# A change to a kernel

A Trainium2 kernel in Tile. Each change is traced through the code before it is run; then its result is given, and at the end why.

## The inputs

From the reference program:

~~~python
D_MODEL = 1024
BATCH = 1
SEQ = 512
DEPTH = 2
N_MIXERS = 2
N_RWKV_LAYERS = (DEPTH + 1) // 2
N_GMLP_LAYERS = DEPTH // 2
N_MEM = 256
RWKV_HEAD = 64
RWKV_HEADS = D_MODEL // RWKV_HEAD
LORA_DECAY = 64
LORA_AAA = 64
LORA_GATE = 160
GN_EPS = 64e-5
GMLP_CHUNK = 128
GMLP_WIDTH = 2 * D_MODEL
GMLP_GROUP_DIM = 128
GMLP_GROUPS = GMLP_WIDTH // GMLP_GROUP_DIM
XATTN_HEADS = 4
XATTN_HEAD_DIM = D_MODEL // XATTN_HEADS
D_FF = 2816
RMS_EPS = 1e-6
kernel_name = "rwkv7_gmlp_interleaved_macaron_memxattn"
~~~

The reference program's inputs, by name, type and shape:

~~~text
x: float32 [1, 512, 1024]
mem: float32 [1, 256, 1024]
mem_norm: float32 [1024]
mem_w_kv: float32 [1024, 2048]
ffn1_norm: float32 [2, 1024]
ffn1_w_in: float32 [2, 1024, 5632]
ffn1_w_out: float32 [2, 2816, 1024]
mix_norm: float32 [2, 1024]
xattn_norm: float32 [2, 1024]
xattn_wq: float32 [2, 1024, 1024]
xattn_wo: float32 [2, 1024, 1024]
ffn2_norm: float32 [2, 1024]
ffn2_w_in: float32 [2, 1024, 5632]
ffn2_w_out: float32 [2, 2816, 1024]
rwkv_mu: float32 [1, 6, 1024]
rwkv_w_rkv: float32 [1, 1024, 3072]
rwkv_w0: float32 [1, 1024]
rwkv_w1: float32 [1, 1024, 64]
rwkv_w2: float32 [1, 64, 1024]
rwkv_a0: float32 [1, 1024]
rwkv_a1: float32 [1, 1024, 64]
rwkv_a2: float32 [1, 64, 1024]
rwkv_g1: float32 [1, 1024, 160]
rwkv_g2: float32 [1, 160, 1024]
rwkv_k_k: float32 [1, 1024]
rwkv_k_a: float32 [1, 1024]
rwkv_r_k: float32 [1, 16, 64]
rwkv_ln_w: float32 [1, 1024]
rwkv_ln_b: float32 [1, 1024]
rwkv_w_o: float32 [1, 1024, 1024]
gmlp_w_uv: float32 [1, 1024, 4096]
gmlp_v_norm: float32 [1, 2048]
gmlp_w_s: float32 [1, 16, 128, 128]
gmlp_b_s: float32 [1, 16, 128]
gmlp_w_o: float32 [1, 2048, 1024]
final_norm: float32 [1024]
~~~

## The kernel

This version passes the check below. Parts that the changes do not touch are left out, as marked.

~~~python
import math
from contextlib import ExitStack
import numpy as np
import concourse.bass as bass
import concourse.tile as tile
from concourse import mybir
F32 = mybir.dt.float32
F32R = mybir.dt.float32r
AF = mybir.ActivationFunctionType
ALU = mybir.AluOpType
PSUM = bass.MemoryType.PSUM
DRAM = bass.MemoryType.DRAM
P = 128
C = 1024
T = 512
NT = T // P
KC = C // P
NF = 22
NMEM = 256
N_L1 = KC * 288
HID = 2048
CH = 64
NCH = T // CH
RMS_EPS = 1e-6
GN_EPS = 64e-5
DECAY = math.exp(-0.5)
MU, W0, A0, KK, KA, RK, VN = 0, 6, 7, 8, 9, 10, 11
NCOL = 13
I_ID, I_MA, I_M32, I_IND, I_SEL = 0, 128, 256, 288, 512
NCON = 640
FFN_GROUPS = (range(0, 6), range(6, 14), range(14, 22))
class Trunk:
    def __init__(self, ctx, tc, ins, out, plan):
# ... lines 34 to 38 left out
        self.const = ctx.enter_context(tc.tile_pool(name="const", bufs=1))
        self.dram = ctx.enter_context(tc.tile_pool(name="dram", bufs=1, space=DRAM))
        self.small = ctx.enter_context(tc.tile_pool(name="small", bufs=2))
        self.con = self.const.tile([P, NCON], F32, name="con")
        nc.sync.dma_start(self.con, ins["consts"])
        self.cols = self.const.tile([P, NCOL, KC], F32, name="cols")
        nc.sync.dma_start(self.cols, ins["cols"])
        self.mhalf = self.const.tile([P, 32], F32, name="mhalf")
        nc.gpsimd.memset(self.mhalf, -0.5)
        self.ident = self.con[:, I_ID : I_ID + P]
        self.kv_scr = [self.dram.tile([P, 1024], F32, name=f"kv_scr{h}") for h in range(4)]
        self.m_scr = self.dram.tile([2, P, 1024], F32, name="m_scr")
        self.mem_todo = True
        self.x_scr = self.dram.tile([NT, P, C], F32, name="x_scr")
    def pool(self, stack, name, bufs, side=None, space=None):
        kw = dict(name=name, bufs=bufs, reuse_waits="tile")
        if side:
            kw["side"] = side
        if space:
            kw["space"] = space
        return stack.enter_context(self.tc.tile_pool(**kw))
    def open_w(self, stack, raw, split):
        self.wraw = self.pool(stack, "wraw", raw)
        self.wspl = self.pool(stack, "wspl", split)
    def open_main(self, stack):
        self.psp = self.pool(stack, "psp", 8, space=PSUM)
        self.open_w(stack, 3, 5)
        self.xp = self.pool(stack, "xp", 1)
        self.actp = self.pool(stack, "actp", 2)
        self.t2 = self.pool(stack, "t2", 2)
        self.tA = self.pool(stack, "tA", 2)
        self.gp = self.pool(stack, "gp", 1)
    def psum(self):
        return self.psp.tile([P, 512], F32, tag="ps", name="ps")
    def act_tile(self, name):
        hi = self.actp.tile([P, KC, T], F32R, tag="a_hi", name=name + "_hi")
        lo = self.actp.tile([P, KC, T], F32R, tag="a_lo", name=name + "_lo")
        return hi, lo
    def split(self, hi, lo, src, eng=None):
        self.nc.scalar.copy(hi, src)
        for i in range(0, hi.shape[-1], 512) if eng is self.nc.gpsimd else ():
            s = slice(i, i + 512)
            eng.tensor_tensor(lo[:, s], src[:, s], hi[:, s].bitcast(F32), ALU.subtract)
        if eng is not self.nc.gpsimd:
            self.nc.vector.tensor_tensor(lo, src, hi.bitcast(F32), ALU.subtract)
    def wload(self, src, n=1024, eng=None):
        raw = self.wraw.tile([P, n], F32, tag="raw", name="wraw")
        self.nc.sync.dma_start(raw, src)
        hi = self.wspl.tile([P, n], F32R, tag="whi", name="whi")
        lo = self.wspl.tile([P, n], F32R, tag="wlo", name="wlo")
        self.split(hi, lo, raw, eng)
        return hi, lo
    def mm3(self, ps, l, r, start, stop):
        mm = self.nc.tensor.matmul
        mm(ps, l[0], r[0], start=start, stop=False)
        mm(ps, l[0], r[1], start=False, stop=False)
        mm(ps, l[1], r[0], start=False, stop=stop)
    def gemm_a(self, ps, w, act, n0=0, n1=T, nk=KC):
        for k in range(nk):
            self.mm3(
                ps[:, n0:n1],
                [q[:, k * P : (k + 1) * P] for q in w],
                [q[:, k, n0:n1] for q in act],
                k == 0,
                k == nk - 1,
            )
    def gemm_b(self, act, src, nch, evac, nt=NT, nbs=2, stag=0, lead=0, first=None):
        nk = 2 * nch
        for nb in range(nbs):
            ps = [self.psum() for _ in range(nt)]
            st = stag if nb == nbs - 1 else nch if lead and nb == 0 else 0
            def step(t, ch, w):
                for a in range(2):
                    k = 2 * ch + a
                    self.mm3(
                        ps[t],
                        [q[:, k, t * P : (t + 1) * P] for q in act],
                        [q[:, a * 512 : (a + 1) * 512] for q in w],
                        k == 0,
                        k == nk - 1,
                    )
# ... lines 120 to 123 left out
            ws = [self.wload(src(nb, ch)) for ch in range(nch - st, nch)]
            if first and nb == 0:
                first()
            for t in range(nt):
                for i, w in enumerate(ws):
                    step(t, nch - st + i, w)
                if self.defer and st and (nb or t >= lead - 1 or not lead):
                    self.flush(1)
                evac(t, nb, ps[t])
    def bcast_row(self, pool, row, n, tag):
        t = pool.tile([P, n], F32, tag=tag, name=tag)
        self.nc.scalar.dma_start(t, row.partition_broadcast(P))
        return t
    def sumsq(self, src, n, eps, prev=None):
        nc = self.nc
        for i in range(0, src.shape[-1], 512):
            junk = self.t2.tile([P, 512], F32, tag="t2b", name="junk")
            ss = self.small.tile([P, 1], F32, tag="ss", bufs=4, name="ss")
            nc.scalar.activation(junk, src[:, i : i + 512], AF.Square, accum_out=ss)
            ms = self.small.tile([P, 1], F32, tag="ms", bufs=8, name="ms")
            nc.vector.tensor_scalar(ms, ss, 1.0 / n, eps if prev is None else prev, ALU.mult, ALU.add)
            prev = ms
        return prev
    def rsqrt(self, ms):
        rs = self.small.tile([P, 1], F32, tag="rs", bufs=4, name="rs")
        self.nc.gpsimd.tensor_tensor(rs, ms, self.mhalf[:, 0:1], ALU.pow)
        return rs
    def rstd(self, src, n, eps):
        return self.rsqrt(self.sumsq(src, n, eps))
    def norm_t(self, src, gain, dst, ms=None, xn=None):
        nc = self.nc
        ms = self.sumsq(src, C, RMS_EPS) if ms is None else self.sumsq(src[:, 512:], C, RMS_EPS, ms)
        rs = self.rsqrt(ms)
        xn = self.tA.tile([P, 1024], F32, tag="xn", name="xn") if xn is None else xn
# ... lines 158 to 160 left out
        def transposes():
            for h in range(2):
                ps = self.psum()
                for j in range(4):
                    k = 4 * h + j
                    nc.tensor.transpose(ps[:, j * P : (j + 1) * P], xn[:, k * P : (k + 1) * P], self.ident)
                dst(h, ps.rearrange("p (k t) -> p k t", k=4))
        return transposes
    def norm_into(self, act, t, src, gain, ms=None):
        def dst(h, ps):
            sl = (slice(None), slice(4 * h, 4 * h + 4), slice(t * P, (t + 1) * P))
            self.split(act[0][sl], act[1][sl], ps)
        return self.norm_t(src, gain, dst, ms)
    def load_x(self, src):
        self.x = self.xp.tile([P, NT, C], F32, tag="x", name="x")
        for t in range(NT):
            self.nc.sync.dma_start(self.x[:, t, :], src[t])
    def begin(self, i):
# ... lines 179 to 185 left out
        if kind == "rwkv":
            self.hT = self.r1.tile([P, KC, T + 1], F32, tag="h", name="hT")
            self.nc.gpsimd.memset(self.hT[:, :, 0:1], 0.0)
            self.pre = self.r1.tile([P, N_L1 + 2 * C], F32, tag="L", name="pre")
            self.nc.scalar.dma_start(self.pre[:, :N_L1], self.ins["lora_1"])
        else:
            self.nT = self.act_tile("nT")
    def norm_next(self, i, t, ms=None):
# ... lines 194 to 196 left out
        if kind == "final":
            ms = self.sumsq(src, C, RMS_EPS) if ms is None else self.sumsq(src[:, 512:], C, RMS_EPS, ms)
            rs = self.rsqrt(ms)
            y = self.tA.tile([P, 1024], F32, tag="xn", name="y")
# ... lines 201 to 205 left out
        elif kind == "rwkv":
            nc.sync.dma_start(self.x_scr[t], src)
            def dst(h, ps):
                nc.scalar.copy(self.hT[:, 4 * h : 4 * h + 4, 1 + t * P : 1 + (t + 1) * P], ps)
            o = N_L1 + (t % 2) * C
            return self.norm_t(src, self.gain, dst, ms, self.pre[:, o : o + C])
        else:
            return self.norm_into(self.nT, t, src, self.gain, ms)
    def add_x(self, scale, final, nxt):
        def evac(t, nb, ps):
            xs = self.x[:, t, nb * 512 : (nb + 1) * 512]
            if scale == 1.0:
                self.nc.vector.tensor_tensor(xs, ps, xs, ALU.add)
            else:
                self.nc.vector.scalar_tensor_tensor(xs, ps, scale, xs, ALU.mult, ALU.add)
            if final and nb == 0:
                if t == 0:
                    self.begin(nxt)
                mss[t] = self.sumsq(xs, C, RMS_EPS)
            if final and nb == 1:
                self.defer.append(self.norm_next(nxt, t, mss[t]))
        mss = {}
        return evac
    def flush(self, n=None):
        for _ in range(len(self.defer) if n is None else n):
            self.defer.pop(0)()
    def ffn(self, l, which, nxt):
# ... lines 233 to 236 left out
        def finish(hT, j, pg, pu):
            s = self.t2.tile([P, T], F32, tag="t2a", name="silu")
            nc.scalar.activation(s, pg, AF.Silu)
            h = self.t2.tile([P, T], F32, tag="t2b", name="h")
            nc.vector.tensor_tensor(h, pu, s, ALU.mult)
            self.split(hT[0][:, j, :], hT[1][:, j, :], h)
        for gi, fs in enumerate(FFN_GROUPS):
# ... lines 244 to 257 left out
            for j in range(j0, len(fs)):
# ... lines 259 to 262 left out
                finish(hT, j, pg, pu)
                if gi == 0 and j == 3 and self.mem_todo:
                    self.mem_prep()
                elif gi == 1 and j == 1:
                    self.flush()
            last = gi == len(FFN_GROUPS) - 1
            c0 = fs[0] // 2
            self.gemm_b(
# ... lines 271 to 273 left out
                self.add_x(0.5, last, nxt),
                stag=len(fs) // 2 if last else 0,
            )
    def mem_prep(self):
        nc = self.nc
        self.mem_todo = False
        gain = self.tA.tile([P, C], F32, tag="xn", name="mgain")
        nc.scalar.dma_start(gain, self.ins["mem_norm"].partition_broadcast(P))
        for t in range(2):
            m = self.tA.tile([P, C], F32, tag="m", name="m")
            nc.scalar.dma_start(m, self.ins["mem"][t * P : (t + 1) * P, :])
            def dst(h, ps, t=t):
                o = self.t2.tile([P, 4, P], F32, tag="t2a", name="mo")
                nc.scalar.copy(o, ps)
                d = self.m_scr[h].rearrange("p (k t) -> p k t", k=4)
                nc.scalar.dma_start(d[:, :, t * P : (t + 1) * P], o)
            self.defer.append(self.norm_t(m, gain, dst, xn=m))
    def mem_load(self):
        mT = self.r1.tile([P, 2, KC, NMEM], F32R, tag="h", name="mT")
        for i in range(4):
            raw = self.wraw.tile([P, 512], F32, tag="raw", name="mraw")
            self.nc.sync.dma_start(raw, self.m_scr[i // 2][:, (i % 2) * 512 : (i % 2) * 512 + 512])
            self.split(*[mT[:, j, 2 * i : 2 * i + 2, :].rearrange("p k t -> p (k t)") for j in range(2)], raw)
        self.mT = mT[:, 0], mT[:, 1]
    def mem_k(self):
# ... lines 299 to 301 left out
        for i in range(2 * KC):
# ... lines 303 to 308 left out
            for k in range(4):
# ... lines 310 to 316 left out
                if k % 2 == 1:
                    yield
            if h == 1:
                o = self.mst.tile([P, NMEM], F32, tag="kst", name="kst")
                nc.scalar.copy(o, ps[:, :NMEM])
                nc.sync.dma_start(self.kv_scr[f // 2][:, (f % 2) * 256 : (f % 2) * 256 + 256], o)
    def mem_v(self):
# ... lines 324 to 326 left out
        for i in range(2 * KC):
# ... lines 328 to 333 left out
            for t in range(2):
                self.mm3(ps[t], [q[:, k, t * P : (t + 1) * P] for q in self.mT], w, k == 0, k == KC - 1)
                yield
            if k == KC - 1:
                for t in range(2):
                    for j in range(2):
                        o = self.mst.tile([P, 256], F32, tag="kst", name="vst")
                        nc.scalar.copy(o, ps[t][:, j * 256 : (j + 1) * 256])
                        nc.sync.dma_start(self.kv_scr[2 * nb + j][:, 512 + t * 256 : 768 + t * 256], o)
    def attn(self, l, nxt):
# ... lines 344 to 347 left out
        with ExitStack() as st:
# ... lines 349 to 364 left out
            def scores(h):
                kv[h] = self.wload(self.kv_scr[h])
                out = []
                for tp in range(2):
# ... lines 369 to 380 left out
                    mx = self.small.tile([P, 2], F32, tag="mx", name="mx")
                    nc.vector.tensor_reduce(mx, ps3, mybir.AxisListType.X, ALU.max)
                    nm = self.small.tile([P, 2], F32, tag="nm", name="nm")
                    nc.vector.tensor_scalar(nm, mx, -1.0 / 16.0, None, ALU.mult)
                    sm = self.small.tile([P, 2], F32, tag="sm", name="sm")
                    p = smp.tile([P, 2, NMEM], F32, tag="p", name="p")
# ... lines 387 to 395 left out
                    rc = self.small.tile([P, 2], F32, tag="rc", name="rc")
# ... lines 397 to 401 left out
            def values(h, p):
                ph = ptp.tile([P, 2, T], F32R, tag="ph", name="ph")
                pl = ptp.tile([P, 2, T], F32R, tag="pl", name="pl")
                for mc in range(2):
                    ps = self.psum()
                    for t in range(NT):
                        nc.tensor.transpose(
                            ps[:, t * P : (t + 1) * P], p[t // 2][:, t % 2, mc * P : (mc + 1) * P], self.ident
                        )
# ... lines 411 to 424 left out
            values(3, pend)
            self.gemm_b(oT, lambda nb, ch: wo[nb, ch], 4, self.add_x(1.0, True, nxt), stag=3)
    def gmlp(self, l, nxt):
        nc = self.nc
        ins = self.ins
        nT = self.nT
        with ExitStack() as st:
            vp = self.pool(st, "vp", 1)
            v = vp.tile([P, NT, HID], F32, name="v")
            ws = vp.tile([P, 16, P], F32, name="ws")
            bs = vp.tile([P, 16, P], F32, name="bs")
            nc.scalar.dma_start(ws, ins["gmlp_w_sT"])
            nc.scalar.dma_start(bs.rearrange("p g t -> p (g t)"), ins["gmlp_b_s"].partition_broadcast(P))
            nc.gpsimd.affine_select(
                ws, ws, pattern=[[0, 16], [1, P]], compare_op=ALU.is_ge, fill=0.0, base=0, channel_multiplier=-1
            )
            def evac_v(t, nb, ps):
                nc.scalar.activation(v[:, t, nb * 512 : (nb + 1) * 512], ps, AF.Gelu_apprx_tanh)
                if nb == 3:
                    rs = self.rstd(v[:, t, :], HID, RMS_EPS)
                    nc.vector.tensor_scalar(v[:, t, :], v[:, t, :], rs, None, ALU.mult)
            self.gemm_b(nT, lambda nb, ch: ins["gmlp_w_v"][nb, ch], 4, evac_v, nbs=4, lead=2)
            for half in range(2):
                us = self.act_tile("us")
                for j in range(8):
# ... lines 450 to 452 left out
                    u = self.t2.tile([P, T], F32, tag="t2a", name="u")
                    nc.scalar.activation(u, pu, AF.Gelu_apprx_tanh)
                    pv = self.psum()
                    for t in range(NT):
                        nc.tensor.matmul(
                            pv[:, t * P : (t + 1) * P],
                            v[:, t, g * P : (g + 1) * P],
                            ws[:, g, :],
                            start=True,
                            stop=True,
                        )
                    m = self.t2.tile([P, NT, P], F32, tag="t2b", name="m")
# ... lines 465 to 476 left out
                self.gemm_b(
# ... lines 478 to 480 left out
                    self.add_x(1.0, half == 1, nxt),
                    stag=4 if half == 1 else 0,
                )
    def rwkv(self, st):
        nc = self.nc
        r2 = self.pool(st, "r2", 1)
        self.AR = r2.tile([P, KC, NCH, P], F32, name="AR")
        self.BK = r2.tile([P, KC, NCH, P], F32, name="BK")
        self.D = r2.tile([P, KC, NCH], F32, name="D")
        self.bon = r2.tile([P, NT, 16], F32, name="bon")
        self.sg = r2.tile([P, T], F32, name="sg"), r2.tile([32, T], F32, name="sg2")
        self.TT = [r2.tile([P, 32, 64], F32, name="TT0"), None]
        self.ivp = self.pool(st, "ivp", 1)
        scp = self.pool(st, "scp", 2, side="right", space=PSUM)
        self.sc = lambda: scp.tile([P, 512], F32, tag="sc", name="sc")
# ... lines 496 to 499 left out
    def rwkv_in(self, st, prologue):
# ... lines 501 to 503 left out
        AR, BK = self.AR, self.BK
# ... lines 505 to 508 left out
        tp = self.pool(tmps, "tp", 2)
        mm = nc.tensor.matmul
        act = nc.scalar.activation
        omu = self.const.tile([P, 6, KC], F32, name="omu")
        nc.vector.tensor_scalar(omu, self.cols[:, 0:6, :], -1.0, 1.0, ALU.mult, ALU.add)
        oka = self.const.tile([P, KC], F32, name="oka")
        nc.vector.tensor_scalar(oka, self.cols[:, KA, :], -1.0, 1.0, ALU.mult, ALU.add)
        nkk = self.const.tile([P, KC], F32, name="nkk")
        nc.vector.tensor_scalar(nkk, self.cols[:, KK, :], -1.0, None, ALU.mult)
        ind = self.const.tile([P, 224], F32R, name="ind")
        nc.vector.tensor_copy(ind, self.con[:, I_IND : I_IND + 224])
        sel = self.const.tile([P, P], F32R, name="sel")
        nc.vector.tensor_copy(sel, self.con[:, I_SEL : I_SEL + P])
        c3 = lambda ap: ap.rearrange("p (c t) -> p c t", c=NCH)
        halves = (slice(0, 64), slice(64, 128))
        def xmix(m, ct):
            t1 = tp.tile([P, T], F32, tag="xm1", name="xm1")
            act(t1, hT[:, ct, 0:T], AF.Identity, scale=col(MU + m, ct))
            xm = tp.tile([P, T], F32, tag="xm2", name="xm2")
            nc.vector.scalar_tensor_tensor(
                xm, hT[:, ct, 1 : T + 1], omu[:, m, ct : ct + 1], t1, ALU.mult, ALU.add
            )
            return xm
        ep_ = self.pool(tmps, "ep_", 1)
        def tmp(tag, dt=F32):
            return ep_.tile([P, T + 1], dt, tag=tag, name=tag, bufs=1 + (tag[0] == "s"))
        with ExitStack() as sl:
            lp = self.pool(sl, "lora", 1)
            lx = self.pool(sl, "lx", 6)
            scm, twa = tmp("fe")[:, :T], tmp("em")[:, :T]
            nc.gpsimd.memset(scm, 1.0)
            nc.gpsimd.memset(c3(scm)[:, :, 0:1], 0.0)
            w2 = lp.tile([P, C], F32, name="w2")
            nc.scalar.dma_start(w2, ins["lora_2"])
            w2s = [lp.tile([P, C], F32R, name=f"w2{i}") for i in range(2)]
            self.split(*w2s, w2)
            tws = [lp.tile([P, T], F32R, name=f"tw{i}") for i in range(2)]
            w1 = self.pre[:, :N_L1].rearrange("p (k m) -> p k m", k=KC)
            pwa, pg, pg2 = [self.psum() for _ in range(3)]
            for half in range(2):
                s = slice(256 * half, 256 * half + 256)
                for ct in range(KC):
                    f = dict(start=ct == 0, stop=ct == KC - 1)
                    h = hT[:, ct, 256 * half + 1 : 256 * half + 257]
                    dx = lx.tile([P, 256], F32, tag="dx", bufs=3, name="dx")
                    nc.gpsimd.tensor_tensor(dx, hT[:, ct, s], h, ALU.subtract)
                    xw, xa, xg = [lx.tile([P, 256], F32, tag="xm", name="xm") for _ in range(3)]
                    for m, z in ((1, xw), (4, xa), (5, xg)):
                        nc.vector.scalar_tensor_tensor(z, dx, col(MU + m, ct), h, ALU.mult, ALU.add)
                    mm(pwa[0:64, s], w1[:, ct, 0:64], xw, **f)
                    mm(pwa[64:128, s], w1[:, ct, 64:128], xa, **f)
                    mm(pg[0:64, s], w1[:, ct, 128:192], xg, **f)
                    mm(pg[64:128, s], w1[:, ct, 192:256], xg, **f)
                    mm(pg2[0:32, s], w1[:, ct, 256:288], xg, **f)
                self.flush()
            act(twa[0:64], pwa[0:64, :], AF.Tanh)
            nc.vector.tensor_copy(twa[64:128], pwa[64:128, :])
            self.split(*tws, twa)
            sg, sg2 = self.sg
            act(sg, pg, AF.Sigmoid)
            act(sg2, pg2[:32, :], AF.Sigmoid)
            L = self.r1.tile([P, KC, T], F32, tag="L", name="L")
            for ct in range(KC):
                cs = slice(ct * P, ct * P + P)
                ps = self.psum()
                self.mm3(ps, [z[0:64, cs] for z in w2s], [z[0:64] for z in tws], True, True)
                s = lx.tile([P, T], F32, tag="s", bufs=2, name="s")
                act(s, ps, AF.Sigmoid, bias=col(W0, ct))
                nc.vector.tensor_tensor_scan(L[:, ct, :], scm, s, 0.0, ALU.mult, ALU.add)
                ps = self.psum()
                self.mm3(ps, [z[64:128, cs] for z in w2s], [z[64:128] for z in tws], True, True)
                act(AR[:, ct, :, 64:128], c3(ps), AF.Sigmoid, bias=col(A0, ct))
            act(self.D, L.rearrange("p k (c t) -> p k c t", c=NCH)[:, :, :, CH - 1], AF.Exp, scale=-DECAY)
        xsp = self.pool(st, "xsp", 8, side="right")
        queue, inv = [], [self.inverse(0), self.inverse(1)]
        now = [0]
        ready, ahead = [False, False], list(range(8))
        def pump(n=1):
            for _ in range(n):
                while queue:
                    if next(queue[0], 1) is None:
                        break
                    queue.pop(0)
            if inv[0] is not None:
                if ready[0] and now[0] >= 0 and next(inv[0], 1) is not None:
                    inv[0] = None
            elif inv[1] is not None and ready[1] and (ahead or self.ttp):
                ahead[:1] = []
                if next(inv[1], 1) is not None:
                    inv[1] = None
        def headsums(ps, parts, eng):
            vs, hs = {}, {}
            for i in range(6):
                if i < 4:
                    vs[i] = parts(i)
                if 0 <= i - 2 < 4:
                    l = ind[:, 32 * (5 - i) : 32 * (5 - i) + P]
                    for j, z in enumerate(hs.pop(i - 2)):
                        mm(ps, l, z, start=i == 2 and j == 0, stop=i == 5 and j == 1)
                if 0 <= i - 1 < 4:
                    hs[i - 1] = tmp("sh", F32R)[:, :T], tmp("sl", F32R)[:, :T]
                    self.split(*hs[i - 1], vs.pop(i - 1), eng)
                yield
        def post_k(nb):
            pn = acc.tile([P, 512], F32, tag="acc", name="pn")
            def part(i):
                ct = 4 * nb + i
                raw, a = AR[:, ct, :, 0:64], AR[:, ct, :, 64:128]
                sq = tmp("sq")[:, :T]
                act(c3(sq), raw, AF.Square, scale=col(KK, ct))
                fe, em = tmp("fe")[:, :T], tmp("em")[:, :T]
                act(em, L[:, ct, :], AF.Exp, scale=DECAY)
                act(c3(fe), a, AF.Identity, scale=col(KA, ct), bias=oka[:, ct : ct + 1])
                nc.vector.tensor_tensor(fe, fe, em, ALU.mult)
                nc.gpsimd.tensor_tensor(a, a, c3(em), ALU.mult)
                for par, rows in enumerate(halves):
                    ko = 64 - 64 * par
                    eng = nc.gpsimd if par else nc.vector
                    eng.tensor_tensor(BK[rows, ct, :, ko : ko + 64], raw[rows], c3(fe[rows]), ALU.mult)
                return sq
            yield from headsums(pn, part, nc.vector)
            n1 = tmp("sq")[:, :T]
            nc.vector.tensor_scalar(n1, pn, 1e-24, None, ALU.max)
            n2 = tmp("fe")[:, :T]
            nc.vector.transpose(n2, n1)
            n3 = tmp("em")[:, :T]
            nc.gpsimd.memset(n3, 0.0)
            b3 = lambda ap: ap.rearrange("p (b h) -> p b h", b=16)[:, :, 0:2]
            yield
            act(b3(n2), b3(n2), AF.Sqrt)
            nc.vector.reciprocal(b3(n3), b3(n2))
            yield
            n4 = tmp("sq")[:, :T]
            nc.vector.transpose(n4, n3)
            ih = tmp("sh", F32R)[:, :T]
            il = tmp("sl", F32R)[:, :T]
            self.split(ih, il, n4)
            yield
            yield
            for i in range(4):
                ct = 4 * nb + i
                rs = slice(32 * i, 32 * i + 32)
                ps = sc()
                mm(ps, sel[rs], ih[rs], start=True, stop=False)
                mm(ps, sel[rs], il[rs], start=False, stop=True)
                ep = tmp("em")
                act(ep[:, 1:], L[:, ct, :], AF.Exp, scale=-DECAY)
                nc.gpsimd.memset(c3(ep[:, 0:T])[:, :, 0:1], 1.0)
                kn = tmp("fe")[:, :T]
                raw, a = AR[:, ct, :, 0:64], AR[:, ct, :, 64:128]
                nc.vector.scalar_tensor_tensor(c3(kn), raw, nkk[:, ct : ct + 1], c3(ps), ALU.mult, ALU.mult)
                nc.gpsimd.tensor_tensor(raw, c3(kn), c3(ep[:, 0:T]), ALU.mult)
                for par, rows in enumerate(halves):
                    bo = 64 * par
                    nc.vector.scalar_tensor_tensor(
                        BK[rows, ct, :, bo : bo + 64], a[rows], -1.0, c3(kn[rows]), ALU.mult, ALU.mult
                    )
                yield
            ready[nb] = True
        def post_r(nb):
            pb = acc.tile([P, 512], F32, tag="acc", name="pb")
            def part(i):
                ct = 4 * nb + i
                ep = tmp("em")[:, :T]
                act(ep, L[:, ct, :], AF.Exp, scale=-DECAY)
                r = AR[:, ct, :, 64:128]
                nc.vector.tensor_tensor(r, r, c3(ep), ALU.mult)
                q = tmp("sq")[:, :T]
                for par, rows in enumerate(halves):
                    ko = 64 - 64 * par
                    nc.vector.scalar_tensor_tensor(
                        c3(q[rows]),
                        r[rows],
                        self.cols[rows, RK, ct : ct + 1],
                        BK[rows, ct, :, ko : ko + 64],
                        ALU.mult,
                        ALU.mult,
                    )
                return q
            yield from headsums(pb, part, nc.gpsimd)
            bs = tmp("sq")[:, :T]
            nc.vector.tensor_copy(bs, pb)
            yield
            ps = sc()
            for t in range(NT):
                nc.tensor.transpose(ps[:, t * P : (t + 1) * P], bs[:, t * P : (t + 1) * P], self.ident)
            nc.vector.tensor_copy(
                self.bon[:, :, 8 * nb : 8 * nb + 8].rearrange("p t (i h) -> p t i h", i=4),
                ps.rearrange("p (t i h) -> p t i h", t=NT, i=4)[:, :, :, 0:2],
            )
        def evac_k(nb, f, ps):
            nc.scalar.copy(AR[:, 4 * nb + f, :, 0:64], c3(ps))
            if f == 3:
                queue.append(post_k(nb))
        def evac_r(nb, f, ps):
            if f == 0:
                while not ready[nb]:
                    pump()
            nc.scalar.copy(AR[:, 4 * nb + f, :, 64:128], c3(ps))
            if f == 3:
                queue.append(post_r(nb))
        def evac_v(nb, t, ps):
            if nb == 0 and t == 0:
                while queue:
                    pump()
                tmps.close()
                self.v = self.r1.tile([P, NT, C], F32, tag="L", name="v")
            nc.scalar.copy(self.v[:, t, nb * 512 : (nb + 1) * 512], ps)
            if nb == 0 and t == 3:
                queue.append(prologue())
        projs = ((2, 1, evac_k), (0, 0, evac_r), (3, 2, evac_v))
        steps = [(p, nb, k) for p in range(3) for nb in range(2) for k in range(KC)]
        xs, ws = {}, {}
        def prepare(i):
            if i >= len(steps):
                return
            p, nb, k = steps[i]
            m, wi, _ = projs[p]
            ws[i] = self.wload(ins["rwkv_w_rkv"][wi, nb, k // 2][:, (k % 2) * 512 : (k % 2) * 512 + 512], 512, nc.gpsimd if p == 2 or (p == 1 and k % 9 == 1) else nc.vector)
            if nb == 0:
                xm = xmix(m, k)
                xh = xsp.tile([P, 2, T], F32R, tag="xs", name="xs")
                nc.scalar.copy(xh[:, 0], xm)
                nc.gpsimd.tensor_tensor(xh[:, 1], xm, xh[:, 0].bitcast(F32), ALU.subtract)
                xs[p, k] = xh[:, 0], xh[:, 1]
        prepare(0)
        prepare(1)
        for i, (p, nb, k) in enumerate(steps):
            if k == 0:
                ps = [self.psum() for _ in range(4)]
            x, w = xs[p, k], ws.pop(i)
            for f in range(4):
                fs = slice(f * P, (f + 1) * P)
                if p == 2:
                    self.mm3(ps[f], [z[:, fs] for z in x], w, k == 0, k == KC - 1)
                else:
                    self.mm3(ps[f], [z[:, fs] for z in w], x, k == 0, k == KC - 1)
            prepare(i + 2)
            now[0] = i
            pump()
            pump()
            if k == KC - 1:
                for f in range(4):
                    projs[p][2](nb, f, ps[f])
        while queue or inv[0] is not None:
            pump()
        return inv[1] or iter(())
    def inverse(self, q):
        nc = self.nc
        AR, BK, ivp = self.AR, self.BK, self.ivp
        sc = lambda: self.sc()
        rows = (slice(0, 64), slice(64, 128))
        m32 = self.con[:, I_M32 : I_M32 + 32]
        MD = ivp.tile([P, 32, 32], F32, tag="MD", name="MD")
        LT = ivp.tile([P, 32, 32], F32, tag="LT", name="LT")
        for k in range(4):
            ct = 4 * q + k
            ps = sc().rearrange("p (h t) -> p h t", h=8)
            for c in range(NCH):
                for par in range(2):
                    r0 = 64 * par
                    nc.tensor.matmul(
                        ps[r0 : r0 + 32, c, :],
                        BK[rows[par], ct, c, r0 : r0 + 32],
                        AR[rows[par], ct, c, 0:64],
                        start=True,
                        stop=True,
                    )
                    nc.tensor.matmul(
                        ps[r0 + 32 : r0 + 64, c, 0:32],
                        BK[rows[par], ct, c, r0 + 32 : r0 + 64],
                        AR[rows[par], ct, c, 32:64],
                        start=True,
                        stop=True,
                    )
            hs = slice(8 * k, 8 * k + 8)
            nc.vector.tensor_tensor(
                MD[:, hs, :], ps[:, :, 0:32], m32.unsqueeze(1).to_broadcast([P, 8, 32]), ALU.mult
            )
            for r0 in (0, 64):
                nc.scalar.copy(LT[r0 : r0 + 32, hs, :], ps[r0 : r0 + 32, :, 32:64])
            yield
        M2 = ivp.tile([P, 32, 32], F32, tag="M2", name="M2")
        nc.vector.transpose(M2, MD.rearrange("p h t -> p t h"))
        X = ivp.tile([P, 32, 32], F32, tag="X", name="X")
        nc.gpsimd.memset(X, 0.0)
        nc.gpsimd.memset(X.rearrange("p t s -> p (t s)")[:, 0:1024:33], 1.0)
        nc.vector.tensor_copy(X[:, 1:32, 0:1], M2[:, 1:32, 0:1])
        work = 0
        for s in range(1, 31):
            n = 31 - s
            tmp = ivp.tile([P, 256], F32, tag="tmp", name="tmp")
            tv = tmp[:, : n * (s + 1)].rearrange("p (t j) -> p t j", t=n)
            nc.vector.tensor_tensor(
                tv,
                M2[:, s + 1 : 32, s : s + 1].to_broadcast([P, n, s + 1]),
                X[:, s : s + 1, 0 : s + 1].to_broadcast([P, n, s + 1]),
                ALU.mult,
            )
            xs = X[:, s + 1 : 32, 0 : s + 1]
            nc.vector.tensor_tensor(xs, xs, tv, ALU.add)
            work += n * (s + 1) + 64
            if work > 380:
                work = 0
                yield
        if self.TT[q] is None:
            self.TT[q] = self.ttp.tile([P, 32, 64], F32, name="TT1")
        TT = self.TT[q]
        A2 = ivp.tile([P, 32, 32], F32, tag="MD", name="A2")
        H = ivp.tile([P, 32, 32], F32, tag="M2", name="H")
        nc.vector.transpose(A2.rearrange("p h s -> p s h"), X.rearrange("p t s -> p s t"))
        yield
        XT = ivp.tile([P, 32, 32], F32, tag="M2", name="XT")
        nc.vector.transpose(XT.rearrange("p h t -> p t h"), X)
        yield
        for r0 in (0, 64):
            r1 = r0 + 32
            nc.scalar.copy(TT[r0 : r0 + 32, :, 0:32], XT[r0 : r0 + 32])
            nc.scalar.copy(TT[r1 : r1 + 32, :, 32:64], XT[r1 : r1 + 32])
            nc.gpsimd.memset(TT[r1 : r1 + 32, :, 0:32], 0.0)
        yield
        for step in range(2):
            for b in range(4):
                ps = sc().rearrange("p (h t) -> p h t", h=16)
                hs = slice(8 * b, 8 * b + 8)
                for h in range(8 * b, 8 * b + 8):
                    for r0 in (0, 64):
                        r1 = r0 + 32
                        if step == 0:
                            o, l, r = ps[r1 : r1 + 32, h % 8, :], LT[r0:r1, h, :], A2[r0:r1, h, :]
                        else:
                            o, l, r = ps[r0:r1, h % 8, :], H[r1 : r1 + 32, h, :], TT[r1 : r1 + 32, h, 32:64]
                        nc.tensor.matmul(o, l, r, start=True, stop=True)
                for r0 in (0, 64):
                    r1 = r0 + 32
                    if step == 0:
                        nc.scalar.copy(H[r1 : r1 + 32, hs, :], ps[r1 : r1 + 32, 0:8])
                    else:
                        nc.scalar.copy(TT[r0:r1, hs, 32:64], ps[r0:r1, 0:8])
                yield
    def rwkv_scan(self, st):
        nc, ins = self.nc, self.ins
        AR, BK, D = self.AR, self.BK, self.D
        sg, sg2 = self.sg
        sc = self.sc
        rows = (slice(0, 64), slice(64, 128))
        mm = nc.tensor.matmul
        cof = lambda q: slice(4 * q, 4 * q + 4)
        def load_par(q):
            p4 = c1.tile([P, 4, 512], F32, tag="par", name="par")
            hs = slice(512 * q, 512 * q + 512)
            for i, k in enumerate(("rwkv_ln_w", "rwkv_ln_b")):
                nc.scalar.dma_start(p4[:, i], ins[k][hs].partition_broadcast(P))
            nc.scalar.dma_start(p4[:, 2], ins["rwkv_g2"][0:P, hs])
            nc.scalar.dma_start(p4[:32, 3], ins["rwkv_g2"][P:160, hs])
            return p4
        def load_v(n):
            q, c = divmod(n, NCH)
            t, tr = c // 2, slice((c % 2) * 64, (c % 2) * 64 + 64)
            SV = cps[n % 2].tile([P, 2, 4, 64], F32, tag="SV", name="SV")
            AV = cps[n % 2].tile([P, 2, 4, 64], F32, tag="AV", name="AV")
            vv = self.v[tr, t, 512 * q : 512 * q + 512].rearrange("p (k a i) -> p a k i", k=4, a=2)
            for par in range(2):
                nc.sync.dma_start(SV[rows[1 - par], par], vv[:, par])
                nc.sync.dma_start(AV[rows[1 - par], par], vv[:, par])
                if c == 0:
                    nc.gpsimd.memset(SV[rows[par], par], 0.0)
            return SV, AV
        def new_m(n):
            return cps[n % 2].tile([P, 2, 4, P], F32, tag="M", name="M")
        def score(n, M, par):
            q, c = divmod(n, NCH)
            ps = sc().rearrange("p (k j) -> p k j", k=4)
            for i in range(4):
                ct = 4 * q + i
                mm(ps[:, i], BK[rows[par], ct, c, :], AR[rows[par], ct, c, :], start=True, stop=True)
            mA = self.con[:, I_MA : I_MA + P].unsqueeze(1).to_broadcast([P, 4, P])
            nc.vector.tensor_tensor(M[:, par], ps, mA, ALU.mult)
            nc.scalar.copy(M[rows[par], par, :, 0:64], AR[rows[par], cof(q), c, 0:64])
            nc.scalar.copy(rz[n % 2][rows[par], par], AR[rows[par], cof(q), c, 64:128])
        def decayed(n):
            q, c = divmod(n, NCH)
            b = BK[:, cof(q), c, :]
            nc.gpsimd.tensor_tensor(b, b, D[:, cof(q), c : c + 1].to_broadcast([P, 4, P]), ALU.mult)
        def turned(n):
            q, c = divmod(n, NCH)
            ps = sc()
            for i in range(4):
                nc.tensor.transpose(ps[:, i * P : (i + 1) * P], BK[:, 4 * q + i, c, :], self.ident)
            BT = cps[n % 2].tile([P, 4, P], F32, tag="BT", name="BT")
            nc.scalar.copy(BT.rearrange("p k j -> p (k j)"), ps)
            return BT
        def gate(t, q, p4):
# ... lines 902 to 904 left out
            v3 = v.rearrange("p (h i) -> p h i", h=8)
            nc.gpsimd.tensor_tensor(
                v3, v3, self.bon[:, t, 8 * q : 8 * q + 8].unsqueeze(2).to_broadcast([P, 8, 64]), ALU.mult
            )
            nc.gpsimd.tensor_tensor(v, v, lnb, ALU.add)
            yield
            ps = sc()
            mm(ps, sg[:, t * P : (t + 1) * P], g2a, start=True, stop=False)
            mm(ps, sg2[:, t * P : (t + 1) * P], g2b[:32], start=False, stop=True)
            yield
            gw = c1.tile([P, 512], F32, tag="gw", name="gw")
            nc.vector.tensor_tensor(gw, ps, lnw, ALU.mult)
            nc.vector.tensor_tensor(v, v, ps, ALU.mult)
            gws[t, q] = gw
        def epilogue(t, q, py):
            y3 = py.rearrange("p (h i) -> p h i", h=8)
            bc = lambda ap: ap.unsqueeze(2).to_broadcast([P, 8, 64])
            small = lambda tag: self.small.tile([P, 8], F32, tag=tag, name=tag)
# ... lines 923 to 926 left out
            nc.vector.tensor_scalar(mn, s1, 1.0 / 64, None, ALU.mult)
            yield
            f = c1.tile([P, 512], F32, tag="yc", name="yc")
            yc = f.rearrange("p (h i) -> p h i", h=8)
            nc.vector.tensor_tensor(yc, y3, bc(mn), ALU.subtract)
            sq = c1.tile([P, 512], F32, tag="sq", name="sq")
            nc.scalar.activation(sq, f, AF.Square)
            yield
            s2 = small("g3")
            nc.vector.tensor_reduce(s2, sq.rearrange("p (h i) -> p h i", h=8), mybir.AxisListType.X, ALU.add)
            vr = small("g4")
            nc.vector.tensor_scalar(vr, s2, 1.0 / 64, GN_EPS, ALU.mult, ALU.add)
            rs = small("g5")
            nc.gpsimd.tensor_tensor(rs, vr, self.mhalf[:, 0:8], ALU.pow)
            nc.vector.tensor_tensor(f, f, gws.pop((t, q)), ALU.mult)
            yield
            nc.vector.tensor_tensor(yc, yc, bc(rs), ALU.mult)
            nc.vector.tensor_tensor(v, v, f, ALU.add)
        def prologue():
            nonlocal cur, M, BT
            new_set()
            yield
            cur = load_v(0)
            M = new_m(0)
            yield
            score(0, M, 0)
            yield
            score(0, M, 1)
            decayed(0)
            yield
            self.mem_load()
            yield
            BT = turned(0)
            yield
        def new_set():
            cps.append(self.pool(st, f"cp{len(cps)}", 1))
            rz.append(cps[-1].tile([P, 2, 4, 64], F32, name="rz"))
            nc.gpsimd.memset(rz[-1], 0.0)
        cps, rz = [], []
        cur = M = BT = None
# ... lines 967 to 976 left out
        def sm():
            return smp.tile([P, 2, 64], F32, tag="sm", name="sm")
        fill = self.mem_k()
        side, gates, gws = [], [], {}
        def pump():
            for s in side, gates:
                if s and next(s[0], 1) is not None:
                    s.pop(0)
            next(inv1, None)
        p4 = load_par(0)
        S0D = None
        py = None
        for n in range(2 * NCH):
# ... lines 990 to 997 left out
            SV, AV = cur
            tt = self.TT[q]
            nx = None if end else load_v(n + 1)
            nm = None if end else new_m(n + 1)
            es = []
            for s in range(2):
                p1 = sm()
                for i in range(2):
                    for par in range(2):
                        k = 2 * s + i
                        mm(p1[rows[par], i, :], M[:, par, k, 0:64], SV[:, par, k, :], start=True, stop=True)
                e1 = cq.tile([P, 2, 64], F32, tag="e1", bufs=3, name="e1")
                if s:
                    nc.scalar.copy(e1, p1)
                else:
                    nc.vector.tensor_copy(e1, p1)
                es.append(e1)
            if not end:
                score(n + 1, nm, 0)
            next(fill, None)
            pump()
            for s in range(2):
                p2 = sm()
                for i in range(2):
                    for par in range(2):
                        r = rows[par]
                        mm(p2[r, i, :], tt[r, (2 * s + i) * NCH + c, :], es[s][r, i, :], start=True, stop=True)
                cs = slice(2 * s, 2 * s + 2)
                nc.vector.tensor_copy(AV[rows[0], 0, cs, :], p2[rows[0]])
                nc.scalar.copy(AV[rows[1], 1, cs, :], p2[rows[1]])
            if not end:
                score(n + 1, nm, 1)
                if c + 2 != NCH:
                    decayed(n + 1)
            next(fill, None)
            pump()
            if not last:
                S1D = cq.tile([P, 4, 64], F32, tag="S0D", name="S0D")
                for s in range(2):
                    cs = slice(2 * s, 2 * s + 2)
                    p3 = sm()
                    for i in range(2):
                        for par in range(2):
                            k = 2 * s + i
                            mm(
                                p3[rows[par], i, :],
                                BT[:, k, 64 * par : 64 * par + 64],
                                AV[:, par, k, :],
                                start=True,
                                stop=True,
                            )
                    for par in range(2):
                        r = rows[par]
                        dst = nx[0][r, par, cs, :]
                        if S0D is None:
                            nc.vector.tensor_copy(dst, p3[r])
                        else:
                            nc.vector.tensor_tensor(dst, p3[r], S0D[r, cs, :], ALU.add)
                if c + 2 < NCH:
                    for par in range(2):
                        r = rows[par]
                        nc.gpsimd.tensor_tensor(
                            S1D[r],
                            nx[0][r, par],
# ... lines 1062 to 1064 left out
                S0D = S1D
            else:
                S0D = None
            next(fill, None)
            pump()
            if c % 2 == 0:
                gates.append(gate(c // 2, q, p4))
                py = yp.tile([P, 512], F32, tag="y", name="y")
            t0 = (c % 2) * 64
            for i in range(4):
                for par in range(2):
                    o = py[t0 : t0 + 64, (2 * i + par) * 64 : (2 * i + par) * 64 + 64]
                    mm(o, rz[n % 2][:, par, i, :], SV[:, par, i, :], start=True, stop=False)
                    mm(o, M[:, par, i, 64:128], AV[:, par, i, :], start=False, stop=True)
            if c % 2 == 1:
                side.append(epilogue(c // 2, q, py))
# ... lines 1081 to 1084 left out
            if not end and c + 2 != NCH:
                BT = turned(n + 1)
            next(fill, None)
            pump()
            cur, M = nx, nm
# ... lines 1090 to 1093 left out
    def rwkv_out(self, nxt):
        nc = self.nc
        yT = self.act_tile("yT")
        def turn(t):
            def go():
                for h in range(2):
                    ps = self.psum()
                    for j in range(4):
                        k = 4 * h + j
                        nc.tensor.transpose(ps[:, j * P : (j + 1) * P], self.v[:, t, k * P : (k + 1) * P], self.ident)
                    sl = (slice(None), slice(4 * h, 4 * h + 4), slice(t * P, (t + 1) * P))
                    self.split(yT[0][sl], yT[1][sl], ps.rearrange("p (k t) -> p k t", k=4))
            return go
        self.defer = [turn(t) for t in range(NT)]
        self.flush(2)
        self.gemm_b(
            yT,
            lambda nb, ch: self.ins["rwkv_w_o"][nb, ch],
            4,
            self.add_x(1.0, True, nxt),
            stag=4,
            lead=1,
# ... lines 1116 to 1146 left out
PLAN = [
# ... lines 1148 to 1157 left out
def _consts():
    p = np.arange(P)[:, None]
    c = np.zeros((P, NCON), np.float32)
    c[:, I_ID : I_ID + P] = np.eye(P)
    t = np.arange(64)[None, :]
    c[:, I_MA : I_MA + 64] = (p % 64) < t
    c[:, I_MA + 64 : I_MA + 128] = (p % 64) <= t
    c[:, I_M32 : I_M32 + 32] = (p % 32) < t[:, :32]
    for par in range(2):
        c[64 * par : 64 * par + 64, I_IND + 96 + par] = 1
        c[par::32, I_SEL + 64 * par : I_SEL + 64 * par + 64] = 1
    return c
# ... lines 1170 to 1172 left out
    def a_type(w):
        k, n = w.shape[-2] // P, w.shape[-1] // P
        w = w.reshape(*w.shape[:-2], k, P, n, P)
        d = w.ndim
        w = w.transpose(*range(d - 4), d - 2, d - 3, d - 4, d - 1)
        return cc(w.reshape(*w.shape[:-2], k * P))
    def b_type(w):
        k, n = w.shape[-2] // 256, w.shape[-1] // 512
        w = w.reshape(*w.shape[:-2], k, 2, P, n, 512)
        d = w.ndim
        w = w.transpose(*range(d - 5), d - 2, d - 5, d - 3, d - 4, d - 1)
        return cc(w.reshape(*w.shape[:-2], 1024))
# ... lines 1185 to 1232 left out
def build(tc, ins, out, plan=PLAN):
    with ExitStack() as ctx:
        Trunk(ctx, tc, ins, out, plan).run()
def kernel(**inputs):
# ... lines 1237 to 1240 left out
    for name, a in _layout(inputs).items():
        arrays[f"in_{name}_dram"] = a
        args[name] = nc.dram_tensor(
            f"in_{name}_dram", a.shape, mybir.dt.from_np(a.dtype), kind="ExternalInput"
        ).ap()
    out = nc.dram_tensor("out_0_dram", (T, C), F32, kind="ExternalOutput").ap()
# ... lines 1247 to 1251 left out
~~~

## The check

Each version is built for the chip and then run in the instruction-level simulator with its race detector on. The run must end, and the outputs must be finite and agree with the reference within bounds. A version can fail by a data race, a semaphore race, a deadlock, NaN or inf, wrong values, a read of memory that it has not written, or a refusal by the build. The simulator fills memory that was never written with NaN and refuses most reads of bytes that still belong to an earlier tile. Tile gives a tile its slot at its first write; tiles of one tag take their slots in the order in which the code first writes them, while other ready work may be reordered; a deadlock over slots is found when the kernel is built.

## Change 1, to the kernel above

~~~diff
--- before.py
+++ after.py
@@ -590,7 +590,7 @@
                         break
                     queue.pop(0)
             if inv[0] is not None:
-                if ready[0] and now[0] >= 0 and next(inv[0], 1) is not None:
+                if ready[0] and now[0] >= 32 and next(inv[0], 1) is not None:
                     inv[0] = None
             elif inv[1] is not None and ready[1] and (ahead or self.ttp):
                 ahead[:1] = []
@@ -619,7 +619,7 @@
                 fe, em = tmp("fe")[:, :T], tmp("em")[:, :T]
                 act(em, L[:, ct, :], AF.Exp, scale=DECAY)
                 act(c3(fe), a, AF.Identity, scale=col(KA, ct), bias=oka[:, ct : ct + 1])
-                nc.vector.tensor_tensor(fe, fe, em, ALU.mult)
+                (nc.gpsimd if nb else nc.vector).tensor_tensor(fe, fe, em, ALU.mult)
                 nc.gpsimd.tensor_tensor(a, a, c3(em), ALU.mult)
                 for par, rows in enumerate(halves):
                     ko = 64 - 64 * par
@@ -672,7 +672,7 @@
                 ep = tmp("em")[:, :T]
                 act(ep, L[:, ct, :], AF.Exp, scale=-DECAY)
                 r = AR[:, ct, :, 64:128]
-                nc.vector.tensor_tensor(r, r, c3(ep), ALU.mult)
+                nc.gpsimd.tensor_tensor(r, r, c3(ep), ALU.mult)
                 q = tmp("sq")[:, :T]
                 for par, rows in enumerate(halves):
                     ko = 64 - 64 * par
@@ -765,22 +765,11 @@
             ct = 4 * q + k
             ps = sc().rearrange("p (h t) -> p h t", h=8)
             for c in range(NCH):
-                for par in range(2):
-                    r0 = 64 * par
-                    nc.tensor.matmul(
-                        ps[r0 : r0 + 32, c, :],
-                        BK[rows[par], ct, c, r0 : r0 + 32],
-                        AR[rows[par], ct, c, 0:64],
-                        start=True,
-                        stop=True,
-                    )
-                    nc.tensor.matmul(
-                        ps[r0 + 32 : r0 + 64, c, 0:32],
-                        BK[rows[par], ct, c, r0 + 32 : r0 + 64],
-                        AR[rows[par], ct, c, 32:64],
-                        start=True,
-                        stop=True,
-                    )
+                for r in rows:
+                    b = BK[r, ct, c, r.start : r.stop]
+                    nc.tensor.matmul(ps[r, c, :], b, AR[r, ct, c, 0:64], start=True, stop=True)
+                if c == 3:
+                    yield
             hs = slice(8 * k, 8 * k + 8)
             nc.vector.tensor_tensor(
                 MD[:, hs, :], ps[:, :, 0:32], m32.unsqueeze(1).to_broadcast([P, 8, 32]), ALU.mult
~~~

### Trace

1. The diff, in order.
   - `pump`: the gate on `inv[0]` changes from `now[0] >= 0` to `now[0] >= 32`. It moves the matmuls, `ivp` tiles and `sc` PSUM tiles of `inverse(0)` later.
   - `post_k.part`: `fe = fe * em` goes to GpSimd when `nb` is 1. SBUF, tags "fe" and "em", [128, 512].
   - `post_r.part`: `r = r * ep` goes to GpSimd. SBUF, `AR[:, ct, :, 64:128]` and tag "em".
   - `inverse`: four 32-row matmuls per chunk become two 64-row matmuls into `ps[r, c, :]`, and a `yield` is added after `c == 3`. PSUM tag "sc", the tiles `BK` and `AR`. The reads of `ps` stay as they were.

2. Hunk 1: does the loop still end? `steps` has 3*2*8 = 48 entries, and index 32 is the first with p = 2. At i = 31, f = 0, nb = 1, `evac_r` runs `while not ready[nb]: pump()`. It needs only `post_k` in `queue`, which `pump` advances whatever `inv[0]` does. At i = 15 and 23 the same holds. The final `while queue or inv[0] is not None` runs with `now[0]` = 47, so the gate is open and `ready[0]` is set. No endless loop.

3. Is `BK` still undecayed when `inverse(0)` reads it? `decayed(0)` multiplies `BK[:, 0:4, 0, :]` in place and runs in `prologue()`, queued at i = 39 with `nb == 0 and t == 3`. The new generator yields twice per k, so its reads of `BK` and `AR` take eight `next` calls. Two pumps per step from i = 32 place them in i = 32 to 35. The prologue can start only at i = 40. Tile tracks the later write against those reads. Closed.

4. Is `TT[1]` finished before chunk n = 8 uses it? The yields are counted.
   - Scoring: 2 for each of 4 k, so 8.
   - Solve: `work` passes 380 at s = 3, 5, 7, 9, 11, 13, 15, 17, 19, 21, 23, 25. Then s = 26 and 27 give 199 + 176 = 375, which does not pass, and s = 28 does. That is 13. The last two sum to 219.
   - Transposes and copies: 3. Last loops: 8.
   - Total 32 yields; it was 28.

   The in-step pumps of i = 32 to 47 give `inv[0]` 32 calls, and `post_r(1)`, queued at i = 31, is drained by about i = 35, so `evac_v` adds none. The final loop ends `inv[0]`, leaving `inv[1]` without a head start. In the scan each n has four visible `pump()` calls, hence 32 by the end of n = 7. The 32nd call issues the last copies into `TT[1]`, before `tt = self.TT[q]` at n = 8. The count fits exactly on the printed lines. Lines 990-997 are left out and may change the margin. `decayed(8)` at n = 7 comes long after the eight scoring calls, which fall in n = 0 and 1.

5. Does the pause at `c == 3` starve the "sc" slots? In `rwkv_in` the pool has `bufs` 2, and `post_r` takes and reads its `ps` inside one segment, so one slot stays free.
   In the scan, if `self.sc` still has two slots, `gate` also holds its `ps` over a yield. `gate(0)` is appended at n = 0 before the fourth pump, and its matmul segment can fall in n = 1, pump 1, followed by the first half of `inverse(1)` k = 2. `score(2, nm, 1)` then wants a third slot.
   Does a cycle follow? The gate's remaining `tensor_tensor(gw, ps, lnw, ...)` and the inverse's remaining matmuls need nothing from that score, and both are other work that may be scheduled first. Either, once the last read of its `ps` is done, releases a slot. No cycle shows in the printed lines; the pool setup of the scan is left out.

6. Hunks 2 and 3: operand legality and ordering. `fe`, `em`, `r` and `ep` all lie in SBUF, and the Trainium skill bars GpSimd only from PSUM. `fe` is written by ScalarE before and read by VectorE or GpSimd after; Tile inserts those waits. The next GpSimd instruction after `fe` reads `fe[rows]` for `par` = 1 on the same partitions, and the tracker covers it too. Shapes agree: `r` is [128, 8, 64], as is `c3(ep)`. Closed.

7. Hunk 4: are the operands legal? For `r` = 64:128, `b` is [64, 64] at partitions 64 to 127, as is `AR[r, ct, c, 0:64]`, and the output is `ps[64:128, c, :]`. Eight chunks of 64 columns are 512 fp32, one bank of 2 KiB. Each matmul has `start=True` and nothing accumulates, so cleared written bits harm nothing; every element read is written. Legal.

8. Hunk 4: does each region still hold what its reader expects? The old code, for `r0` = 0:
   - rows 0:32 held `BK` columns 0:32 against `AR` times 0:64, that is blocks (0,0) and (0,1);
   - rows 32:64, columns 0:32 held `BK` columns 32:64 against `AR[rows[par], ct, c, 32:64]`, the second diagonal block (1,1), deliberately placed at column 0.

   The new matmul writes row j, column t as `BK` j against `AR` t for all 64 by 64. So rows 32:64, columns 0:32 now hold `BK` 32:64 against `AR` times 0:32, block (1,0). Block (1,1) sits at columns 32:64.

9. Does the reader move along? The unchanged line takes `MD[:, hs, :], ps[:, :, 0:32], m32...`: columns 0:32 on all 128 partitions. For partitions 32:64 and 96:128 it gets block (1,0). `LT` copies only `ps[r0 : r0 + 32, :, 32:64]`, which is right, so the right (1,1) block is never read. Trial element, row 33, column 5: the old value is k of token 33 against a of token 37; the new one is token 33 against token 5, a later key against an earlier query.

10. Does the mask hide it? `c[:, I_M32 : I_M32 + 32] = (p % 32) < t[:, :32]` depends on p modulo 32. At p = 33, t = 5 it is 1 < 5, so the wrong value is kept. About half of each such 32 by 32 block passes.

11. Where does it go? `M2`, the solve into `X`, then `XT`, copied as `TT[r1 : r1 + 32, :, 32:64]`, and through `A2` and `H` into the off-diagonal part. `TT` multiplies `es` in the p2 matmuls to form `AV`, which feeds both the output `py` and the carried state. All heads and chunks are affected, on every schedule.

12. Finite or not? The acausal products carry `em` = exp(DECAY * L) at a later token against exp(-DECAY * L) at an earlier one, so entries exceed their proper size by a growth over up to 31 tokens. The 30 solve trips multiply such entries. With strong decay that could overflow fp32; with weak decay it stays finite. The decay inputs are not printed, so overflow is possible but not established.

13. Weighing. The scheduling hunks close, the tightest being the 32 calls for `TT[1]`. The certain fault is the unchanged `ps[:, :, 0:32]` reading block (1,0) for the lower halves, with no race and no unwritten read. The forecast is wrong values, with overflow to inf or NaN as the second possibility.

Verdict before the run: it gives wrong values (chance of passing: 4 in 100).

### Result

The version produced NaN or inf.

~~~text
NonfiniteError: tmp_4529 has 4 nonfinite elements, 0.01220703125%
~~~

## Trying a fix

Step 9 found it, and step 12 allowed the overflow. The count fits `tmp` in `inverse`: 4 of its 128 * 256 = 32768 elements is 0.01220703125%. The `MD` reader has to take columns 32:64 on partitions 32:64 and 96:128.

~~~diff
--- before.py
+++ after.py
@@ -772,7 +772,9 @@
                     yield
             hs = slice(8 * k, 8 * k + 8)
-            nc.vector.tensor_tensor(
-                MD[:, hs, :], ps[:, :, 0:32], m32.unsqueeze(1).to_broadcast([P, 8, 32]), ALU.mult
-            )
+            for r0 in range(0, P, 32):
+                rs, o = slice(r0, r0 + 32), r0 % 64
+                nc.vector.tensor_tensor(
+                    MD[rs, hs, :], ps[rs, :, o : o + 32], m32[rs].unsqueeze(1).to_broadcast([32, 8, 32]), ALU.mult
+                )
             for r0 in (0, 64):
                 nc.scalar.copy(LT[r0 : r0 + 32, hs, :], ps[r0 : r0 + 32, :, 32:64])
~~~

Each 32-row group now reads its own diagonal block: columns 0:32 at partitions 0 and 64, columns 32:64 at 32 and 96. The mask is sliced on the same partitions, and `MD` is written in full. The `LT` copy was already right. No tile or yield is added, so the 32 calls for `TT[1]` still fit. The remaining risk is the "sc" slot held over the new pause, or a left-out line in the scan. Chance of passing: 88 in 100.

The patched version passed the check.

The pass confirms that, once each 32-row group reads its own diagonal block, the solve stays finite and the outputs agree with the reference; the patched version was not run on a chip. The patch cures the fault and keeps the merged matmuls. It gives up the single masked multiply: four VectorE instructions now fill `MD` for each k. The moved gate and the GpSimd hunks passed only together, so none is proven alone.

## Why change 1 failed

The rule that decides the case is the code's: whichever columns the reader takes on a group of 32 partitions must hold that group's diagonal block. Before the change the second matmul of each pair protected it, by writing `AR[rows[par], ct, c, 32:64]` products into `ps[r0 + 32 : r0 + 64, c, 0:32]`.

What the trace left open is the size. `m32` keeps entries with j' < t, where the key token is 32 + j' and the query token is t. The key carries `em` up to its own token and the query carries `ep` up to t - 1, so an entry grows over 33 - (t - j') tokens, 2 to 32, where the proper block decays. Trips s = 1 to 30 then multiply already grown rows of `X` by `M2`, so a chain of unit steps gathers about 32 tokens of growth per step. Even modest decay can pass the fp32 range, depending on the inputs.

A chip would form the same wrong products, and the Trainium skill gives VectorE fp32 arithmetic, so it would be harmed (not run).

The trace in hindsight. Steps 8 to 10 hold. Step 11 is wrong on one route: `H` is made from `LT[r0:r1, h, :]` and `A2[r0:r1, h, :]`, upper rows that stay right, so the wrong block reaches the off-diagonal part only through `TT[r1 : r1 + 32, h, 32:64]` in the second of the last loops.

Step 12 gave the growth as "up to 31 tokens", one short of 32, and noted that "The 30 solve trips multiply such entries", but never multiplied them out, and step 13 ranked finite wrong values first. `DECAY = math.exp(-0.5)` is about 0.607 per token at most, so one entry can carry exp(19.4), and fp32 overflows near exp(88.7). About five such factors suffice if key products and gates do not shrink them, and a chain can hold up to 31. The drawn decay is not printed, so overflow was not certain from the printed lines. Where it happens in `tmp` it is reported first, as the message shows, before the outputs are compared.

The yield counts in step 4 (8 + 13 + 3 + 8 = 32) hold on recount. Three slips change nothing in the outcome. Step 9 calls the `BK` factor k, but the columns that `inverse` reads are those that `post_k` fills with the negated product of `a[rows]` and `kn[rows]`. Step 2 names a wait at i = 15, where `evac_k` runs and has no `while` loop. Step 6 calls the `fe[rows]` product the next GpSimd instruction after `fe`, but `nc.gpsimd.tensor_tensor(a, a, c3(em), ALU.mult)` stands between them.

To carry over. When matmuls feeding a triangular solve are merged, check that every slice the unchanged reader takes still holds the same block. If an acausal block gets in, compound its exponential growth through the solve before choosing between wrong values and overflow.
